# A change to a kernel

A Trainium2 kernel in raw Bass. Each change is traced through the code before it is run; then its result is given, and at the end why.

## The inputs

From the reference program:

~~~python
D_MODEL = 1024
BATCH = 1
SEQ = 512
DEPTH = 2
GRID_W = 64
CTX_LEN = 256
N_MIXERS = 2
N_MLA_LAYERS = (DEPTH + 1) // 2
N_CONV_LAYERS = DEPTH // 2
MLA_HEADS = 8
QK_NOPE = 128
QK_ROPE = 64
QK_DIM = QK_NOPE + QK_ROPE
V_DIM = 128
Q_LORA = 384
KV_LORA = 256
ROPE_FREQS = QK_ROPE // 4
ROPE_THETA = 10000.0
ATTN_SCALE = QK_DIM ** -0.5
Q_BLOCK = 128
CONV_WIDTH = 3
N_EXPERTS = 16
EC_CAPACITY = 2
D_EXPERT = 1024
EPS = 1e-6
ADA_INIT = 0.5
kernel_name = "hybrid_mla_shortconv_ecmoe_dit"
_drawn_inputs = setup_inputs
def setup_inputs(seed: int = 0) -> dict:
    key = jax.random.key(seed)
    ks = jax.random.split(key, 24)
    def nrm(k, shape, scale):
        return jax.random.normal(k, shape, jnp.float32) * scale
    return {
        "x": nrm(ks[0], (BATCH, SEQ, D_MODEL), 1.0),
        "c": nrm(ks[1], (BATCH, D_MODEL), 1.0),
        "ctx": nrm(ks[2], (BATCH, CTX_LEN, D_MODEL), 1.0),
        "c_ctx": nrm(ks[3], (D_MODEL,), 1.0),
        "norm_mix": 1.0 + nrm(ks[4], (DEPTH, D_MODEL), 0.1),
        "norm_ffn": 1.0 + nrm(ks[5], (DEPTH, D_MODEL), 0.1),
        "ada_w": nrm(ks[6], (DEPTH, D_MODEL, 6 * D_MODEL), ADA_INIT * D_MODEL ** -0.5),
        "ada_b": nrm(ks[7], (DEPTH, 6 * D_MODEL), 0.01),
        "mla_w_in": nrm(ks[8], (N_MLA_LAYERS, D_MODEL, Q_LORA + KV_LORA + QK_ROPE), D_MODEL ** -0.5),
        "mla_q_norm": 1.0 + nrm(ks[9], (N_MLA_LAYERS, Q_LORA), 0.1),
        "mla_w_qb": nrm(ks[10], (N_MLA_LAYERS, Q_LORA, MLA_HEADS * QK_DIM), Q_LORA ** -0.5),
        "mla_kv_norm": 1.0 + nrm(ks[11], (N_MLA_LAYERS, KV_LORA), 0.1),
        "mla_w_kvb": nrm(ks[12], (N_MLA_LAYERS, KV_LORA, MLA_HEADS * (QK_NOPE + V_DIM)), KV_LORA ** -0.5),
        "mla_q_gain": 1.0 + nrm(ks[13], (N_MLA_LAYERS, QK_DIM), 0.1),
        "mla_k_gain": 1.0 + nrm(ks[14], (N_MLA_LAYERS, QK_DIM), 0.1),
        "mla_w_out": nrm(ks[15], (N_MLA_LAYERS, MLA_HEADS * V_DIM, D_MODEL), (MLA_HEADS * V_DIM) ** -0.5),
        "conv_w_in": nrm(ks[16], (N_CONV_LAYERS, D_MODEL, 3 * D_MODEL), D_MODEL ** -0.5),
        "conv_w": nrm(ks[17], (N_CONV_LAYERS, CONV_WIDTH, D_MODEL), CONV_WIDTH ** -0.5),
        "conv_w_out": nrm(ks[18], (N_CONV_LAYERS, D_MODEL, D_MODEL), D_MODEL ** -0.5),
        "router_w": nrm(ks[19], (DEPTH, D_MODEL, N_EXPERTS), D_MODEL ** -0.5),
        "exp_w_gate": nrm(ks[20], (DEPTH, N_EXPERTS, D_MODEL, D_EXPERT), D_MODEL ** -0.5),
        "exp_w_up": nrm(ks[21], (DEPTH, N_EXPERTS, D_MODEL, D_EXPERT), D_MODEL ** -0.5),
        "exp_w_down": nrm(ks[22], (DEPTH, N_EXPERTS, D_EXPERT, D_MODEL), D_EXPERT ** -0.5),
    }
def setup_inputs(seed=0):
    import zlib
    import numpy as np
    out = dict(_drawn_inputs(seed))
    spreads = {}
    factors = {'ctx': 4.267,
     'ada_b': 3.113,
     'mla_q_norm': 8.0,
     'mla_kv_norm': 5.673,
     'mla_q_gain': 8.0,
     'mla_k_gain': 8.0,
     'norm_ffn': 4.217}
    for name, (base, spread) in spreads.items():
        noise = np.random.default_rng([zlib.crc32(name.encode()), seed]).standard_normal(out[name].shape)
        drawn = base * np.exp(spread * noise) if base else spread * noise
        out[name] = __import__('jax').numpy.asarray(drawn.astype(out[name].dtype))
    for name, factor in factors.items():
        out[name] = (out[name] * factor).astype(out[name].dtype)
    return out
~~~

## The kernel

This version passes the check below. Parts that the changes do not touch are left out, as marked.

~~~python
from contextlib import ExitStack
import numpy as np
import concourse.bass as bass
from concourse import mybir
F32 = mybir.dt.float32
U32 = mybir.dt.uint32
ALU = mybir.AluOpType
ACT = mybir.ActivationFunctionType
AX = mybir.AxisListType
P = 128
BANK = 512
GRID_W = 64
ROPE_THETA = 10000.0
EPS = 1e-6
EC_CAPACITY = 2
# ... lines 16 to 18 left out
    def link(self, ins):
        self.n = self.n + 1
        ins.then_inc(self.sem, 1)
        self.eng.wait_ge(self.sem, self.n)
# ... lines 23 to 25 left out
def build(nc, x, c, ctx, c_ctx, norm_mix, norm_ffn, ada_w, ada_b, mla_w_in, mla_q_norm, mla_w_qb,
          mla_kv_norm, mla_w_kvb, mla_q_gain, mla_k_gain, mla_w_out, conv_w_in, conv_w, conv_w_out,
          router_w, exp_w_gate, exp_w_up, exp_w_down, ident_in, rope_in, tok_in, out):
    _, T, D = x.shape
    CX = ctx.shape[1]
    KEYS = CX + T
    KC = D // P
    XT, CT = T // P, CX // P
    NT = XT + CT
    QL, KVL = mla_q_norm.shape[1], mla_kv_norm.shape[1]
    QC, KVC = QL // P, KVL // P
    QK = mla_q_gain.shape[1]
# ... lines 38 to 40 left out
    HEADS = mla_w_qb.shape[2] // QK
    PAIRS = HEADS // 2
    LAT = mla_w_in.shape[2]
    VD = mla_w_kvb.shape[2] // HEADS - NOPE
    E, FF = exp_w_gate.shape[1], exp_w_gate.shape[3]
    CAP = EC_CAPACITY * T // E
    SCALE = float(QK) ** -0.5
    HALF = D // 2
# ... lines 49 to 53 left out
    assert VD == P and D == FF == 2 * BANK and T == BANK and CAP * 2 == P and D == KC * P and LAT == QL + KVL + ROPE
    es = ExitStack()
    with es:
# ... lines 57 to 61 left out
        W = sb("work", 24576)
        PS = es.enter_context(nc.psum_tensor("ps", [P, 8, BANK], F32))
# ... lines 64 to 71 left out
        ident = sb("ident", P)
# ... lines 73 to 97 left out
        lists = [[W[0:E, lo + step * n:lo + step * n + P] for n in range(7)] for lo, step in ((19456, P), (16384, T))]
# ... lines 99 to 121 left out
        first_ada = [view((R[0], W)[u // 2], (u % 2) * 2 * GROUP, 2, GROUP) for u in range(FIRST_LOADS)]
        w_in = view(R[2], 0, KC, LAT)
        hT = view(R[1], 0, KC, KEYS)
        junk_in = view(R[1], 6144, D)
        pT = [view(R[0], j * 3072, NT, T) for j in range(2)]
        pT_both = R[0][:, 0:6144].rearrange("p (j a b) -> p j a b", j=2, b=T)
        sqq = view(R[0], 6144, XT, QK)
        sqk = view(R[0], 6144, NT, NOPE)
        q_rot = view(R[0], 7680, XT, 2 * ROPE)
        rtmp = [R[0][:, 6912 + m * 256:7168 + m * 256] for m in range(3)] + [R[1][:, 7936:8192]]
        oT = view(R[1], 0, HEADS, T)
        kr_s = view(R[1], 7168, NT, 2 * ROPE)
        mla_out = [view(R[2], h * KC * BANK, KC, BANK) for h in range(2)]
        ada_buf = [view(R[2], h * 2 * GROUP, 2, GROUP) for h in range(2)]
        ada_acc = R[0][:, 0:GROUP]
        ada_slice = [R[0][:, m * GROUP:(m + 1) * GROUP] for m in (1, 2, 3)]
        gate_w = [view(R[2], h * 4 * D, 4, D) for h in range(2)]
        SLOT = 4 * FF
        SLOT_AT = [(W, 0), (W, SLOT), (W, 2 * SLOT), (R[1], SLOT), (R[0], 0), (R[0], SLOT), (R[1], 0), (R[2], 0), (R[2], SLOT), (W, 20480)]
        ORDER = [list(range(10)), [7, 8, 0, 1, 2, 4, 3, 6, 5, 9]]
        SLOTS = len(SLOT_AT)
        slot_rows = [view(t, lo, 4, FF) for t, lo in SLOT_AT]
        slot_cols = [view(t, lo, KC, HALF) for t, lo in SLOT_AT]
        CONV_SLOT = {(1, 0): 6, (2, 0): 7, (0, 0): 8, (1, 1): 0, (2, 1): 1, (0, 1): 2}
# ... lines 146 to 151 stand in the diff
            before = n // SLOTS + 1
            if L == 0:
                return before
            sl = slot_of(L, n)
            return before + sum(slot_of(0, m) == sl for m in range(CHUNKS)) + (sl in CONV_SLOT.values()) + (sl in OUT_SLOT)
        def last_use(sl):
            return max(m for m in range(CHUNKS) if slot_of(0, m) == sl)
        def conv_loads(sl):
            return 1 + sum(slot_of(0, m) == sl for m in range(CHUNKS))
        hT1 = slot_cols[HT1_SLOT]
        xnc = view(W, 16384, XT, D)
        zT = view(W, 16384, KC, T)
        c_sb = view(W, 20480, 2, T)
        u_pad = view(W, 21504, 2, T + 2)
        p1_sb = view(gate_ffn, 0, 2, T // 2)
        u2_sb, u3_sb, u4_sb = (view(W, lo, T // 2) for lo in (22532, 22788, 24068))
        SUMS_AT = SLOT_AT[SUMS_SLOT]
        h_sums = [view(SUMS_AT[0], SUMS_AT[1] + n * 2 * T, KC // 2, T // 2) for n in range(3)]
        w_sums = [[view(t, lo, KC // 2, P) for t, lo in at] for at in (
            ((SUMS_AT[0], SUMS_AT[1] + 6 * T), (SUMS_AT[0], SUMS_AT[1] + 7 * T), (ada_part[0], 0)),
            ((W, 23044), (W, 23556), (ada_part[1], 0)))]
        TRIPLES = 12
        PART = (1, 2, 0)
# ... lines 175 to 180 left out
        def halves_of(u):
# ... lines 182 to 184 left out
            lo, hi = slice(0, KC // 2), slice(KC // 2, KC)
# ... lines 186 to 214 left out
        half_in = [sem(f"half_in{n}") for n in range(3)]
        slot_in = [sem(f"slot_in{n}") for n in range(SLOTS)]
# ... lines 217 to 244 left out
        cst_ps, cst_ok, slots_f, slots_T, slots_ready = (sem(n) for n in ("cst_ps", "cst_ok", "slots_f", "slots_T", "slots_ready"))
        (used, half_used, tok_ok, xs_in0, xs_in1, xs_T, xs_mod, silu_ok, hid_ok, hid_T, hidT_ok,
         y_ok, pick_ok, spread, added) = layer_sems(
            "used", "half_used", "tok_ok", "xs_in0_", "xs_in1_", "xs_T", "xs_mod",
# ... lines 249 to 274 left out
        def _(sp):
# ... lines 276 to 285 left out
            def load_mix_bias(L):
                sp.dma_start(gate_mix, ada_b[L:L + 1, 2 * D:3 * D].to_broadcast([P, D])).then_inc(misc_in, 16)
            def load_ffn_bias(L):
                for h in range(2):
                    sp.dma_start(gate_ffn[64 * h:64 * h + 64, :],
                                  ada_b[L:L + 1, 5 * D + HALF * h:5 * D + HALF * (h + 1)].to_broadcast([64, HALF])
# ... lines 292 to 297 left out
            for h in range(2):
                sp.dma_start(rope_gain[:, h, :], (mla_q_gain, mla_k_gain)[h][:, NOPE:QK].to_broadcast([P, ROPE])).then_inc(misc_in, 16)
# ... lines 300 to 315 left out
                             ).then_inc(gate_in[h], 16)
            for n in range(UNITS):
                if n == GATE_AT:
                    for h in range(2):
                        sp.wait_ge(unit_mm, GATE_AT - 1 + h)
                        load_gate(0, h)
                    sp.wait_ge(gate_added, 5)
                elif n == GATE_AT + 1:
                    sp.wait_ge(gate_mm, 1)
                elif n >= 2:
                    sp.wait_ge(unit_mm, n - 1)
                c, kp = unit_of(n)
                (L, lo), (other, _) = GROUPS[c]
                for kk in range(2):
                    rows, buf = slice((2 * kp + kk) * P, (2 * kp + kk + 1) * P), ada_buf[n % 2][:, kk, :]
                    if L == other:
                        sp.dma_start(buf, ada_w[L, rows, lo * D:lo * D + GROUP]).then_inc(unit_in[n % 2], 16)
                    else:
                        sp.dma_start(buf.rearrange("p (l n) -> p l n", l=2), ada_w[:, rows, lo * D:(lo + 1) * D].rearrange("l p n -> p l n")
                                     ).then_inc(unit_in[n % 2], 16)
            def load_chunk(L, n):
                w, half = (exp_w_gate, exp_w_up, exp_w_down)[n % 6 // 2], n % 2
                dst = slot_rows[slot_of(L, n)]
                src = w[L, n // 6][half * HALF:(half + 1) * HALF, :].rearrange("(p m) n -> p m n", m=4)
# ... lines 340 to 345 stand in the diff
            def load_ring(L):
                for n in range(SLOTS, CHUNKS):
                    if n in SPLIT:
                        sp.wait_ge(half_used[L], n - SLOTS + 1)
                    else:
                        sp.wait_ge(used[L], n - SLOTS + 1)
                    load_chunk(L, n)
            sp.wait_ge(proj, 10 * PAIRS)
            load_chunk(0, 0)
            load_chunk(0, 1)
            for h, done in ((0, mixw_in[0]), (1, out_half_in)):
                sp.wait_ge(unit_mm, UNITS - 1 + h)
                sp.dma_start(mla_out[h], mla_w_out[0, :, h * BANK:(h + 1) * BANK].rearrange("(k p) n -> p k n", p=P)
                             ).then_inc(done, 16)
            sp.wait_ge(pv_done, HEADS)
            sp.dma_start(acc, x[0].rearrange("(t p) d -> p t d", p=P)).then_inc(xres_in, 16)
            sp.wait_ge(krs_ready, PAIRS)
            for n in (2, 3, 4, 5, 9):
                load_chunk(0, n)
            sp.wait_ge(mo_done[0], nth(XT - 1, 0))
            load_chunk(0, 7)
            sp.wait_ge(mo_done[0], 2 * XT)
            load_chunk(0, 6)
            sp.wait_ge(x_new[0], 2 * XT)
# ... lines 370 to 372 left out
            def load_conv(m, h):
                sl = CONV_SLOT[m, h]
                sp.dma_start(slot_cols[sl], conv_w_in[0, :, m * D + h * HALF:m * D + (h + 1) * HALF].rearrange("(k p) n -> p k n", p=P)
                             ).then_inc(slot_in[sl], 16)
# ... lines 377 to 379 left out
            def load_out(h):
                sp.dma_start(slot_cols[OUT_SLOT[h]], conv_w_out[0, :, h * HALF:(h + 1) * HALF].rearrange("(k p) n -> p k n", p=P)
                             ).then_inc(slot_in[OUT_SLOT[h]], 16)
# ... lines 383 to 414 left out
        def _(pe):
            mm, tr = nc.tensor.matmul, nc.tensor.transpose
            def ada_slices(bank, src, k0, first, last_k):
                for kk in range(2):
                    for g in range(4):
                        last = mm(PS[32 * g:32 * g + 32, bank, :], cond_T[:, k0 + kk, :], src[:, kk, g * BANK:(g + 1) * BANK],
# ... lines 421 to 425 left out
            def slices_sum():
                pe.wait_ge(slice_added, KC)
                for g in range(4):
                    last = mm(PS[32 * g:32 * g + 32, ADA_BANK, :], ones.to_broadcast([P, 32]), ada_acc[:, g * BANK:(g + 1) * BANK],
                              start=True, stop=True)
                last.then_inc(ada_main, 1)
            def gate_sum(L, acc_w, bank):
                pe.wait_ge(gate_added, KC * (L + 1))
                for h in range(2):
                    last = mm(PS[64 * h:64 * h + 64, bank, :], ones.to_broadcast([P, 64]), acc_w[:, h * HALF:(h + 1) * HALF],
                              start=True, stop=True)
                last.then_inc(gate_mm, 1)
            def ada_collect(c):
                first = GROUPS[c][0][1]
                sums = ada_part[c % 2]
                for q in range(4):
                    cols = sums[:, q * P:(q + 1) * P] if first == 0 else quarter(sums, q)
                    last = tr(PS[:, MOD_BANK[c], q * P:(q + 1) * P], cols, ident)
                if first == 2:
                    for h in range(2):
                        last = mm(PS[:, GATE_BANKS[c][h], :], ident[:, 32 * h:32 * h + 1].to_broadcast([P, P]), sums,
# ... lines 447 to 450 left out
            tr(PS[:, 7, 0:2 * KC], cond_rows[0:2 * KC, :], ident[0:2 * KC, 0:2 * KC]).then_inc(setup_T, 1)
            def input_T(g):
# ... lines 453 to 459 left out
                for q in range(4):
                    k, t = (g, CT + q) if g < KC else (2 * (g - KC) + q // 2, q % 2)
                    last = tr(PS[:, b, q * P:(q + 1) * P], rows_in[:, t, k * P:(k + 1) * P], ident)
# ... lines 463 to 470 left out
            tr(PS[:, 7, P:P + NR], vec_rows[0:NR, :], ident[0:NR, 0:NR])
            for m in range(4):
                last = tr(PS[:, 7, 2 * P + 16 * m:2 * P + 16 * m + NFR], quarter(ffn_rows[0:NFR, :], m), ident[0:NFR, 0:NFR])
# ... lines 474 to 501 left out
            def low_rank_T(n):
# ... lines 503 to 505 left out
                if TILES[n] >= CT:
                    for q in range(QC):
                        tr(PS[:, 0, q * P:(q + 1) * P], lat[:, n % 2, q * P:(q + 1) * P], ident)
                for q in range(KVC):
                    last = tr(PS[:, 1, q * P:(q + 1) * P], lat[:, n % 2, QL + q * P:QL + (q + 1) * P], ident)
# ... lines 511 to 553 left out
            def turn(n, groups):
# ... lines 555 to 561 left out
                for g in groups:
# ... lines 563 to 586 left out
                    for q, src in enumerate(srcs[g]):
                        last = tr(PS[:, 4 + g % 2, q * P:(q + 1) * P], src, ident)
                    last.then_inc(trn, 1)
            def pair(i):
# ... lines 591 to 610 left out
                def probs_T(t):
                    for n, (b, parts) in enumerate(PT_PARTS):
# ... lines 613 to 616 left out
                        elif n == 2:
                            if t == XT - 1:
                                pe.wait_ge(oT_ready, 2 * i + 1)
                            elif ahead:
                                pe.wait_ge(proj_a, 5 * i + 6 + t)
                            elif t == 0:
# ... lines 623 to 628 left out
                        for c, (j, q) in enumerate(parts):
                            last = tr(PS[:, b, c * P:(c + 1) * P], prob[:, j, q * P:(q + 1) * P], ident)
                        last.then_inc(pT_done, 1)
                def values(m):
                    if m == 1:
                        pe.wait_ge(oT_ready, 2 * i + 1)
                    elif ahead:
# ... lines 636 to 713 left out
            def mixer_out(L):
# ... lines 715 to 734 left out
                def rows(t, h):
# ... lines 736 to 738 left out
                    elif L == 0:
                        pe.wait_ge(pT_a, 8 * PAIRS)
                        pe.wait_ge(pT_d, XT * PAIRS)
                    for q in range(4):
                        last = tr(PS[:, 4 + h, q * P:(q + 1) * P], quarter(acc[:, t, :], 4 * h + q), ident)
# ... lines 744 to 768 left out
                def fold_constant():
                    pe.wait_ge(cst_ok, 3 * L + 1)
                    mm(PS[:, 6, 2 * P + E:2 * P + 2 * E], cst.to_broadcast([P, P]), fold, start=True, stop=True).then_inc(cst_ps, 1)
                def gates_T(t):
# ... lines 773 to 775 left out
                    tr(PS[0:E, 7, 0:P], aff[:, t, :], ident).then_inc(affT_ps, 1)
# ... lines 777 to 808 left out
                logits(2, 0)
                product(2, 1, range(0, 4))
                rows(3, 0)
                product(2, 1, range(4, 8))
                logits(3, 0)
                product(3, 1, range(0, 2))
                rows(2, 1)
                product(3, 1, range(2, 4))
                logits(2, 1)
                product(3, 1, range(4, 6))
                fold_logits(2)
                product(3, 1, range(6, 8))
                rows(3, 1)
                logits(3, 1)
                fold_logits(3)
                gates_T(2)
                gates_T(3)
                if L == 0:
                    pe.wait_ge(pT_a, 8 * PAIRS)
                    pe.wait_ge(pT_d, XT * PAIRS)
                    pe.wait_ge(unit_added, UNITS)
                    pe.wait_ge(sq, XT)
                    ada_collect(PAIRS - 1)
                    ada_collect(PAIRS)
# ... lines 833 to 845 stand in the diff
                        last = tr(PS[:, 2, q * P:(q + 1) * P], quarter(xs, q), ident)
                    last.then_inc(xs_T[L], 1)
                def halves(bank, lhsT, n0):
# ... lines 849 to 858 stand in the diff
                                          slot_rows[sl][:, m, h * BANK:(h + 1) * BANK],
                                          start=j == 0 and m == 0, stop=j == 1 and m == 3)
                            if m == 1 and n < len(SPLIT):
                                last.then_inc(half_used[L], 1)
                        last.then_inc(used[L], 1)
                def spread_rows(e, r):
                    if r == 0:
                        pe.wait_ge(y_ok[L], e + 1)
                        pe.wait_ge(pick_ok[L], e + 1)
                    if 2 * e + r >= 1:
                        pe.wait_ge(added[L], XT * e + 2 * r)
                    for t in (2 * r, 2 * r + 1):
                        for h in range(2):
                            last = mm(PS[:, 4 + 2 * (t % 2) + h, :], pick[64 * h:64 * h + 64, t * P:(t + 1) * P],
                                      y_s[64 * h:64 * h + 64, :], start=True, stop=True)
# ... lines 874 to 880 stand in the diff
                    if e >= 1:
                        spread_rows(e - 1, 0)
                        pe.wait_ge(hid_ok[L], e)
# ... lines 884 to 891 stand in the diff
                        last = tr(PS[:, 3, q * P:(q + 1) * P], quarter(hid, q), ident)
# ... lines 893 to 899 stand in the diff
                for t in range(XT):
                    pe.wait_ge(added[L], XT * (E - 1) + max(t - 1, 0))
                    for h in range(2):
                        last = mm(PS[:, 4 + 2 * (t % 2) + h, :], pick[64 * h:64 * h + 64, t * P:(t + 1) * P],
                                  y_s[64 * h:64 * h + 64, :], start=True, stop=True)
                    last.then_inc(spread[L], 1)
            mixer_out(0)
            experts(0)
            def conv_T(t):
                for g in range(KC):
                    last = tr(PS[:, 4 * (t // 2) + g // 2, (2 * (g % 2) + t % 2) * P:(2 * (g % 2) + t % 2 + 1) * P],
                              xnc[:, t, g * P:(g + 1) * P], ident)
                    if t % 2 and g % 2:
                        last.then_inc(inT, 1)
            def conv_product(u, q):
                A11, A12, A21, A22 = halves_of(u)
                S1, S2, S4 = w_sums[u % 2]
                T1, T2, T4 = h_sums
                lo, hi, t0, t1 = slice(0, KC // 2), slice(KC // 2, KC), slice(0, T // 2), slice(T // 2, T)
                left, right = {
                    "P1": (A11, hT1[:, lo, t0]), "P2": (A12, hT1[:, hi, t0]), "P6": (S2, T2), "P7": (A21, hT1[:, lo, t1]),
                    "P4": (A22, T4), "P5": (S1, T1), "P3": (S4, hT1[:, hi, t1])}[q]
                n = product_no(u, q) - 1
                if n >= 8:
# ... lines 924 to 933 left out
            def first_product(u):
                sl = CONV_SLOT[PART[u % 3], u // 6]
                pe.wait_ge(slot_in[sl], 16 * conv_loads(sl))
# ... lines 937 to 968 left out
        def _(act):
# ... lines 970 to 973 left out
            act.dma_start(ident, ident_in).then_inc(cond_in, 16)
# ... lines 975 to 980 left out
            for lo, src in vecs:
                act.dma_start(vec_rows[lo:lo + src.shape[0], :], src).then_inc(vec_in, 16)
# ... lines 983 to 1019 left out
            def take(n, s):
                act.wait_ge(proj, 10 * n + s + 1)
                dst = qtok[:, s, :] if s < XT else kvtoks[n % 2][:, s - XT, :]
                f(dst, PS[:, 6, 0:dst.shape[1]], ACT.Copy).then_inc(proj_a, 1)
# ... lines 1024 to 1037 left out
            def take_T(n, g):
# ... lines 1039 to 1041 left out
                elif g == 2:
                    ins = f(qTr, PS[:, 4, :], ACT.Copy)
                elif g == 4:
# ... lines 1045 to 1182 left out
        def _(dve):
# ... lines 1184 to 1190 left out
            v.tensor_reduce(fold, ident.rearrange("p (g r) -> p r g", g=4)[:, 0:E, :], AX.X, ALU.add)
# ... lines 1192 to 1205 left out
            def col(lo, n, m, t=vec):
                return t[:, lo:lo + n].unsqueeze(2).to_broadcast([P, n, m])
            def ada_take(c):
                dve.wait_ge(ada_sum, c + 1)
                sums = PS[:, MOD_BANK[c], :].rearrange("p (q r) -> p q r", q=4)
                for g in range(4):
                    (L, n), half = GROUPS[c][g // 2], g % 2
                    m, kind = n // 3, n % 3
                    if kind < 2:
                        last = v.tensor_tensor(modv[L][m][:, kind, 4 * half:4 * half + 4, :], sums[:, :, 32 * g:32 * g + 2],
                                               col((16, V_ADA)[m == 0] + 16 * L + KC * kind + 4 * half, 4, 2, (ffn_vec, vec)[m == 0]),
                                               ALU.add)
                    else:
# ... lines 1219 to 1221 left out
                        last = v.tensor_tensor(row, PS[:, GATE_BANKS[c][half], :], row, ALU.add)
                last.then_inc(ada_out, 1)
                for L, n in GROUPS[c]:
                    m = n // 3
                    if n % 3 == 1:
                        dve.wait_ge(ada_out, c + 1)
                        v.scalar_tensor_tensor(out=scl[L][m], in0=modv[L][m][:, 1], scalar=1.0,
                                               in1=col((0, V_NM)[m == 0] + KC * L, KC, 2, (ffn_vec, vec)[m == 0]), op0=ALU.add,
# ... lines 1230 to 1232 left out
            for g in range(1, KC, 2):
                dve.wait_ge(inT, g + 1)
                v.tensor_scalar(hT[:, g, CX:KEYS], PS[:, T_BANKS[g % 6], :], scl[0][0][:, g, 0:1], modv[0][0][:, 0, g, 0:1],
                                ALU.mult, ALU.add).then_inc(inT_d, 1)
            def take_context(g):
                dve.wait_ge(inT, g + 1)
                for q in range(2):
                    k = 2 * (g - KC) + q
                    last = v.tensor_scalar(hT[:, k, 0:CX], PS[:, 6 + g % 2, q * CX:(q + 1) * CX],
                                           scl[0][0][:, k, 1:2], modv[0][0][:, 0, k, 1:2], ALU.mult, ALU.add)
# ... lines 1243 to 1269 left out
            def add_slice(k):
# ... lines 1271 to 1273 left out
                else:
                    dve.wait_ge(slice_added, k)
                    ins = v.scalar_tensor_tensor(out=ada_acc, in0=ada_slice[k % 3], scalar=cond_T[:, k, 0:1], in1=ada_acc,
                                                 op0=ALU.mult, op1=ALU.add)
# ... lines 1278 to 1291 left out
            def turn_krot():
                dve.wait_ge(misc_in, 16 * 11)
                own.link(v.tensor_tensor(krot, kraw, rope_gain[:, 1:2, :].to_broadcast([P, NT, ROPE]), ALU.mult))
# ... lines 1295 to 1304 left out
                own.link(v.tensor_tensor(r4[:, :, :, 1, :], tm[0], tm[1], ALU.add))
                v.tensor_copy(krot[:, CT:NT, :], kraw[:, CT:NT, :]).then_inc(krot_ready, 1)
                dve.wait_ge(krot_ready, 1)
            def take(n, s):
                dve.wait_ge(proj, 10 * n + s + 1)
                dst = qtok[:, s, :] if s < XT else kvtoks[n % 2][:, s - XT, :]
                v.tensor_copy(dst, PS[:, 7, 0:dst.shape[1]]).then_inc(proj_d, 1)
            def add_gate(L, k):
# ... lines 1313 to 1317 left out
                else:
                    dve.wait_ge(gate_added, KC * L + k)
                    ins = v.scalar_tensor_tensor(out=gate_mix if L == 1 and k == KC - 1 else rows, in0=rows, scalar=cond_T[:, k, 0:1],
                                                 in1=gate_w[(k - 1) // 4][:, (k - 1) % 4, :], op0=ALU.mult, op1=ALU.add)
                ins.then_inc(gate_added, 1)
            def take_gate(L, bank):
                dve.wait_ge(gate_mm, L + 1)
                v.tensor_tensor(gate_ffn, PS[:, bank, :], gate_ffn, ALU.add)
            def add_unit(n):
# ... lines 1327 to 1332 left out
                else:
                    dve.wait_ge(unit_added, n)
                    ins = v.tensor_tensor(sums, PS[:, UNIT_BANK[n], :], sums, ALU.add)
# ... lines 1336 to 1338 left out
            def sum_q(n, m):
                dve.wait_ge(sq_ready, 4 * n + m + 1)
                v.tensor_reduce(smal[:, 12 + 4 * m:16 + 4 * m], sqq, AX.X, ALU.add).then_inc(ss_ready, 1)
            def turn_q(n):
                dve.wait_ge(sq_ready, 4 * n + 2)
                v.tensor_tensor(qr, qr, rope_gain[:, 0:1, :].to_broadcast([P, 8, ROPE]), ALU.mult).then_inc(qg_ready, 1)
# ... lines 1345 to 1352 left out
            def sum_k(n, m):
                ss = smal[:, 6 * m:6 * m + 6]
                dve.wait_ge(sq_ready, 4 * n + 3 + m)
                own.link(v.tensor_reduce(ss, sqk, AX.X, ALU.add))
                v.tensor_tensor(ss.rearrange("p (t h) -> p t h", h=2), ss.rearrange("p (t h) -> p t h", h=2),
                                stat[:, 32 + 3 * m:35 + 3 * m].unsqueeze(2).to_broadcast([P, 3, 2]), ALU.add).then_inc(ss_ready, 1)
            def scale(n):
# ... lines 1360 to 1363 left out
                v.tensor_tensor(kk, kk, smal[:, 32:44].unsqueeze(2).to_broadcast([P, 2 * NT, NOPE]), ALU.mult).then_inc(kn_ready, 1)
                own.link(v.tensor_scalar(smal[:, 52:60], smal[:, 44:52], -SCALE, None, ALU.mult))
                own.link(v.tensor_scalar(smal[:, 44:52], smal[:, 44:52], SCALE, None, ALU.mult))
            def take_T(n, g):
# ... lines 1368 to 1370 left out
                elif g == 3:
                    ins = v.tensor_copy(kT[:, 0, 0:BANK], PS[:, 5, :])
                elif g == 5:
# ... lines 1374 to 1459 left out
            def router_part(L):
                A = scl[L][1]
                affT = affTs[L]
                rows_v, rows_f, rows_d, slots_i, slots_v, tops, numbers = lists[L]
                rows_m = slots_v
                top_v = [tops[:, n * CAP:(n + 1) * CAP] for n in range(2)]
                top_i = [numbers[:, n * CAP:(n + 1) * CAP].bitcast(U32) for n in range(2)]
                def add_mix(t, h):
                    cols = slice(h * HALF, (h + 1) * HALF)
# ... lines 1469 to 1475 left out
                    v.tensor_tensor(row, prod, row, ALU.add).then_inc(x_new[L], 1)
# ... lines 1477 to 1485 left out
                def gates(t):
                    dve.wait_ge(lg_done, XT * L + t + 1)
                    dve.wait_ge(r_ok, XT * L + t + 1)
                    own.link(v.scalar_tensor_tensor(out=lg, in0=PS[:, 6, 2 * P:2 * P + E], scalar=stat[:, 8 + t:9 + t], in1=lg_const,
                                                    op0=ALU.mult, op1=ALU.add))
# ... lines 1491 to 1499 left out
                def best(n, r0, r1):
# ... lines 1501 to 1503 left out
                    for r in range(r0, r1):
# ... lines 1505 to 1507 left out
                        if r < CAP // 8 - 1:
# ... lines 1509 to 1513 left out
                v.tensor_tensor(router[L], router[L], A[:, :, 0:1].to_broadcast([P, KC, E]), ALU.mult).then_inc(cst_ok, 1)
# ... lines 1515 to 1540 left out
                best(0, 6, 7)
                gates(2)
                add_mix(3, 1)
                own.link(v.max(top_v[0][:, CAP - 8:CAP], affT[:, 0:2 * P]))
                weigh(2)
                take_xT(3)
                v.max_index(top_i[0][:, CAP - 8:CAP], top_v[0][:, CAP - 8:CAP], affT[:, 0:2 * P])
                take_parts(3)
                root(3)
                gates(3)
                take_gates(2)
                rev = slice(CAP - 1, None, -1)
                v.tensor_copy(pair_of(rows_v), top_v[0][:, rev].unsqueeze(1).to_broadcast([E, 2, CAP]))
                for h in range(2):
                    last = v.tensor_scalar(rows_f[:, h * CAP:(h + 1) * CAP], top_i[0][:, rev], 2.0, float(h), ALU.mult, ALU.add)
                weigh(3)
                take_gates(3)
                best(1, 0, CAP // 8)
                for h in range(2):
                    v.tensor_scalar(slots_i[:, h * CAP:(h + 1) * CAP], top_i[1], 2.0, float(4 * P + h), ALU.mult, ALU.add)
                late = top_v[1].unsqueeze(1).to_broadcast([E, 2, CAP])
                own.link(v.tensor_tensor(pair_of(rows_m), pair_of(rows_v), late, ALU.is_ge))
                own.link(v.tensor_tensor(rows_d, rows_f, slots_i, ALU.subtract))
                own.link(v.tensor_tensor(rows_d, rows_d, rows_m, ALU.mult))
# ... lines 1565 to 1572 stand in the diff
                    dve.wait_ge(misc_in, 16 * 14)
                    dve.wait_ge(gate_mm, 2)
                    own.link(v.tensor_tensor(gate_ffn, PS[:, GATE_BANK, :], gate_ffn, ALU.add))
                if L == 0:
                    ada_take(PAIRS - 1)
                    ada_take(PAIRS)
                    dve.wait_ge(mod_ready, 4)
            def experts(L):
# ... lines 1581 to 1591 stand in the diff
                    else:
                        dve.wait_ge(spread[L], 2 * e)
                    v.tensor_scalar(pick, tok_ids, row_f[:, e:e + 1], None, ALU.is_equal).then_inc(pick_ok[L], 1)
                def add_rows(e, r):
                    dve.wait_ge(spread[L], 2 * e + r + 1)
                    for t in (2 * r, 2 * r + 1):
                        row = acc[:, t, :].rearrange("p (a b) -> p a b", a=2)
                        b = 4 + 2 * (t % 2)
                        v.tensor_tensor(row, PS[:, b:b + 2, :], row, ALU.add).then_inc(added[L], 1)
                modulate(0, 0)
                pick_rows(0)
                for e in range(E):
                    if e >= 1:
                        add_rows(e - 1, 0)
                    dve.wait_ge(silu_ok[L], e + 1)
                    dve.wait_ge(used[L], 6 * e + 4)
                    if e >= 1:
                        dve.wait_ge(hid_T[L], e)
                    v.tensor_tensor(hid, hid, PS[:, 1, :], ALU.mult).then_inc(hid_ok[L], 1)
                    if e < E - 1:
                        modulate(e + 1, (e + 1) % 2)
                    if e >= 1:
                        add_rows(e - 1, 1)
                        pick_rows(e)
                    dve.wait_ge(used[L], 6 * e + 6)
                    v.scalar_tensor_tensor(out=y_s, in0=PS[:, 2, :], scalar=gate_e[:, e:e + 1],
                                           in1=gate_ffn, op0=ALU.mult, op1=ALU.mult).then_inc(y_ok[L], 1)
            def add_last(L, t):
                dve.wait_ge(spread[L], 2 * (E - 1) + t + 1)
                row = acc[:, t, :].rearrange("p (a b) -> p a b", a=2)
                b = 4 + 2 * (t % 2)
                v.tensor_tensor(row, PS[:, b:b + 2, :], row, ALU.add).then_inc(added[L], 1)
            def normalize(t):
                dve.wait_ge(x_final, t + 1)
                own.link(v.reciprocal(stat[:, 8 + t:9 + t], stat[:, 8 + t:9 + t]))
                v.tensor_scalar(xnc[:, t, :], acc[:, t, :], stat[:, 8 + t:9 + t], None, ALU.mult).then_inc(xn_in, 1)
            router_part(0)
            experts(0)
            def take_conv(half):
                for g in range(KC // 2):
                    dve.wait_ge(inT, 12 + 4 * half + g // 2 + 1)
                    v.tensor_scalar(hT1[:, g, half * T // 2:(half + 1) * T // 2],
                                    PS[:, 4 * half + g // 2, (g % 2) * T // 2:(g % 2 + 1) * T // 2],
                                    scl[1][0][:, g, 0:1], modv[1][0][:, 0, g, 0:1], ALU.mult, ALU.add).then_inc(inT_d, 1)
            def weight_sums(u):
                sl = CONV_SLOT[PART[u % 3], u // 6]
                A11, A12, A21, A22 = halves_of(u)
                S1, S2, S4 = w_sums[u % 2]
                dve.wait_ge(slot_in[sl], 16 * conv_loads(sl))
                if u >= 2:
# ... lines 1642 to 1647 stand in the diff
                T1, T2, T4 = h_sums
                lo, hi, t0, t1 = slice(0, KC // 2), slice(KC // 2, KC), slice(0, T // 2), slice(T // 2, T)
                dve.wait_ge(inT_d, 16)
                v.tensor_tensor(T1, hT1[:, lo, t1], hT1[:, lo, t0], ALU.subtract).then_inc(h_summed, 1)
                dve.wait_ge(inT_a, 3 * KC // 2)
                dve.wait_ge(h_summed, 1)
                v.tensor_tensor(T2, hT1[:, hi, t1], T1, ALU.subtract).then_inc(h_summed, 1)
                v.tensor_tensor(hT1[:, lo, t1], hT1[:, hi, t1], hT1[:, lo, t1], ALU.subtract).then_inc(h_summed, 1)
                dve.wait_ge(h_summed, 2)
                v.tensor_tensor(T4, hT1[:, hi, t0], T2, ALU.subtract).then_inc(h_summed, 1)
            def taps(u, half):
                n = tiles_of(u)[half]
                w3 = [vec[:, V_CONV + m * KC + n:V_CONV + m * KC + n + 1] for m in range(3)]
                own.link(v.tensor_scalar(zT[:, n, :], u_pad[:, half, 0:T], w3[0], None, ALU.mult))
                for m in (1, 2):
                    own.link(v.scalar_tensor_tensor(out=zT[:, n, :], in0=u_pad[:, half, m:T + m], scalar=w3[m], in1=zT[:, n, :],
                                                    op0=ALU.mult, op1=ALU.add))
            def join(u):
                m, (a, b) = PART[u % 3], tiles_of(u)
                t0, t1 = slice(0, T // 2), slice(T // 2, T)
                rows = [u_pad[:, n, 1:T + 1] if m == 2 else c_sb[:, n, :] for n in range(2)]
                prod = {q: PS[:, bank_of(u, q), 0:T // 2] for q in LATE}
                def c11():
                    dve.wait_ge(conv_mm, product_no(u, "P2"))
                    dve.wait_ge(p1_copied, u + 1)
                    v.tensor_tensor(rows[0][:, t0], prod["P2"], p1_sb[:, u % 2, :], ALU.add).then_inc(joined, 1)
# ... lines 1674 to 1677 left out
                v.tensor_tensor(u2_sb, prod["P6"], p1_sb[:, u % 2, :], ALU.add).then_inc(joined, 1)
# ... lines 1679 to 1682 left out
                v.tensor_tensor(u3_sb, prod["P7"], u2_sb, ALU.add).then_inc(joined, 1)
                dve.wait_ge(conv_mm, product_no(u, "P5"))
                dve.wait_ge(joined, join_no(u, "U3"))
                v.tensor_tensor(rows[1][:, t1], prod["P5"], u3_sb, ALU.add).then_inc(joined, 1)
                v.tensor_tensor(u4_sb, prod["P5"], u2_sb, ALU.add).then_inc(joined, 1)
                if u >= 2:
                    c11()
                if m == 0:
                    taps(u, 1)
                dve.wait_ge(conv_mm, product_no(u, "P4"))
                v.tensor_tensor(rows[1][:, t0], prod["P4"], u3_sb, ALU.add).then_inc(joined, 1)
                if m != 1:
                    dve.wait_ge(joined, join_no(u, "C21"))
                    dst = zT[:, b, :] if m == 0 else rows[1]
                    v.tensor_tensor(dst, c_sb[:, 1, :], dst, ALU.mult)
                if m == 0:
                    v.tensor_tensor(zT[:, a, t0], c_sb[:, 0, t0], zT[:, a, t0], ALU.mult).then_inc(z_ready, 1)
                dve.wait_ge(conv_mm, product_no(u, "P3"))
                dve.wait_ge(joined, join_no(u, "U4"))
                v.tensor_tensor(rows[0][:, t1], prod["P3"], u4_sb, ALU.add).then_inc(joined, 1)
                if m != 1:
                    dve.wait_ge(joined, join_no(u, "C12"))
                if m == 2:
# ... lines 1706 to 1719 stand in the diff
            for n in range(2):
                v.memset(u_pad[:, n, 0:1], 0.0)
                own.link(v.memset(u_pad[:, n, T + 1:T + 2], 0.0))
            weight_sums(1)
            for u in range(TRIPLES):
                join(u)
                if u + 2 < TRIPLES:
                    weight_sums(u + 2)
                if u in (5, 8):
                    if u == 8:
                        dve.wait_ge(w_scaled, 2 * KC)
                    for m in range(4):
                        add_gate(1, 4 * (u == 8) + m)
            router_part(1)
            experts(1)
            for t in range(XT):
                add_last(1, t)
        @block.gpsimd
        def _(pool):
            g = nc.gpsimd
            own = Chain(pool, pool_step)
            pool.wait_ge(krot_ready, 1)
            def pair(i):
# ... lines 1743 to 1749 left out
                g.tensor_tensor(o5[:, :, :, 1, :], t8[0], t8[1], ALU.add).then_inc(qrot_p, 1)
                pool.wait_ge(rk_ready, i + 1)
                g.tensor_tensor(kr_s.rearrange("p t (h n) -> p t h n", h=2),
                                krot.unsqueeze(2).to_broadcast([P, NT, 2, ROPE]),
                                smal[:, 32:44].rearrange("p (t h) -> p t h", h=2).unsqueeze(3).to_broadcast([P, NT, 2, ROPE]),
# ... lines 1755 to 1757 left out
            def experts(L):
# ... lines 1759 to 1769 left out
                for e in range(E):
                    gather(e)
                    if e == 1:
                        for h in range(2):
                            pool.dma_start(tok_ids[64 * h:64 * h + 64, :], tok_in[h:h + 1, :].to_broadcast([64, T])
# ... lines 1775 to 1777 left out
            for h in (1, 0):
                sl = OUT_SLOT[h]
                pool.wait_ge(slot_in[sl], 16 * (conv_loads(sl) + (sl in CONV_SLOT.values())))
# ... lines 1781 to 1793 left out
def kernel(**inputs):
# ... lines 1795 to 1798 left out
    host["ident"] = np.eye(P, dtype=np.float32)
    host["rope"] = rope_tables(host["x"].shape[1], (host["mla_q_gain"].shape[1] - P) // 4)
    host["tok"] = 2 * np.arange(host["x"].shape[1], dtype=np.float32)[None, :] + np.arange(2, dtype=np.float32)[:, None]
    arrays, args = {}, []
    for name, a in host.items():
        arrays[f"in_{name}_dram"] = a
        args.append(nc.dram_tensor(f"in_{name}_dram", a.shape, mybir.dt.from_np(a.dtype), kind="ExternalInput").ap())
    args.append(nc.dram_tensor("out_0_dram", host["x"].shape, F32, kind="ExternalOutput").ap())
# ... lines 1807 to 1809 left out
~~~

## The check

Each version is built for the chip and then run in the instruction-level simulator with its race detector on. The run must end, and the outputs must be finite and agree with the reference within bounds. A version can fail by a data race, a semaphore race, a deadlock, NaN or inf, wrong values, a read of memory that it has not written, or a refusal by the build. The simulator fills memory that was never written with NaN and refuses most reads of bytes that still belong to an earlier tile. The race detector takes semaphore waits and drains, with what follows from them, as order. Queue order serves between TensorE's matmuls and transposes, except in the row-tile case below; on another engine it does not order a compute instruction's write after an earlier compute instruction's read, whatever the distance. It also counts as data races, when nothing orders them, two engines on one PSUM bank and 32-partition quadrant, reads included; two matmuls from different row tiles of one tiling mode into one bank and quadrant; and two Pool instructions in which different Q7 cores both read or both write the same 16 partitions, the cores being counted from each operand's start partition. A wait on an engine's compute instruction covers its earlier compute instructions. Most reads of SBUF or PSUM bytes last written under another tensor's name are refused, padding included.

## Change 1, to the kernel above

~~~diff
--- before.py
+++ after.py
@@ -146,6 +146,7 @@
         OUT_SLOT, HT1_SLOT, SUMS_SLOT = (6, 5), 3, 4
         CHUNKS = 6 * E
         SPLIT = [SLOTS, SLOTS + 1, SLOTS + 2]
+        LAST_UP = CHUNKS - 3
         def slot_of(L, n):
             return ORDER[L][n % SLOTS]
         def loads_of(L, n):
@@ -340,6 +341,9 @@
                 if n in SPLIT:
                     sp.dma_start(dst[:, 0:2, :], src[:, 0:2, :]).then_inc(half_in[n - SLOTS], 16)
                     sp.wait_ge(used[L], n - SLOTS + 1)
+                    sp.dma_start(dst[:, 2:4, :], src[:, 2:4, :]).then_inc(slot_in[slot_of(L, n)], 16)
+                elif n == LAST_UP:
+                    sp.dma_start(dst[:, 0:2, :], src[:, 0:2, :]).then_inc(half_in[0], 16)
                     sp.dma_start(dst[:, 2:4, :], src[:, 2:4, :]).then_inc(slot_in[slot_of(L, n)], 16)
                 else:
                     sp.dma_start(dst, src).then_inc(slot_in[slot_of(L, n)], 16)
@@ -833,13 +837,13 @@
                 else:
                     gate_sum(1, gate_mix, GATE_BANK)
                 pe.wait_ge(slots_f, L + 1)
-                tr(PS[:, 7, 0:E], lists[L][3], ident[0:E, 0:E])
+                tr(PS[:, 7, 0:E], lists[L][3], ident[0:E, 0:E]).then_inc(slots_T, 1)
                 tr(PS[:, 7, E:2 * E], lists[L][4], ident[0:E, 0:E]).then_inc(slots_T, 1)
             def experts(L):
                 def rows_T(e):
                     pe.wait_ge((xs_in0, xs_in1)[e % 2][L], 16 * (e // 2) + 16)
                     if e >= 1:
-                        pe.wait_ge(xs_mod[L], e)
+                        pe.wait_ge(xs_mod[L], e + 1)
                     if e >= 2:
                         pe.wait_ge(y_ok[L], e - 1)
                     for q in range(4):
@@ -849,10 +853,16 @@
                     for j in range(2):
                         n = n0 + j
                         sl = slot_of(L, n)
+                        if n == LAST_UP:
+                            spread_rows(E - 2, 1)
                         for m in range(4):
-                            if m == 0 and n in SPLIT:
-                                pe.wait_ge(half_in[n - SLOTS], 16 * (L + 1))
-                            elif m == 0 or m == 2 and n in SPLIT:
+                            if n == 0 and m % 2 == 0:
+                                pe.wait_ge(xs_mod[L], m // 2 + 1)
+                            if m == 0 and n == LAST_UP:
+                                pe.wait_ge(half_in[0], 16 * (2 * L + 2))
+                            elif m == 0 and n in SPLIT:
+                                pe.wait_ge(half_in[n - SLOTS], 16 * (2 * L + 1 if n == SLOTS else L + 1))
+                            elif m == 0 or m == 2 and (n in SPLIT or n == LAST_UP):
                                 pe.wait_ge(slot_in[sl], 16 * loads_of(L, n))
                             for h in range(2):
                                 last = mm(PS[64 * h:64 * h + 64, bank, :], lhsT[:, m * P + 64 * j:m * P + 64 * j + 64],
@@ -874,7 +884,8 @@
                     last.then_inc(spread[L], 1)
                 rows_T(0)
                 for e in range(E):
-                    pe.wait_ge(xs_mod[L], e + 1)
+                    if e >= 1:
+                        pe.wait_ge(xs_mod[L], e + 2)
                     if e >= 1:
                         pe.wait_ge(silu_ok[L], e)
                     halves(0, xsT[:, e % 2, :], 6 * e)
@@ -884,8 +895,9 @@
                     halves(1, xsT[:, e % 2, :], 6 * e + 2)
                     if e < E - 1:
                         rows_T(e + 1)
+                    if 1 <= e < E - 1:
+                        spread_rows(e - 1, 1)
                     if e >= 1:
-                        spread_rows(e - 1, 1)
                         pe.wait_ge(hidT_ok[L], e)
                     pe.wait_ge(hid_ok[L], e + 1)
                     for q in range(4):
@@ -893,7 +905,7 @@
                     last.then_inc(hid_T[L], 1)
                     pe.wait_ge(hidT_ok[L], e + 1)
                     if e < E - 1:
-                        pe.wait_ge(xs_mod[L], e + 2)
+                        pe.wait_ge(xs_mod[L], e + 3)
                     halves(2, hidT, 6 * e + 4)
                 pe.wait_ge(y_ok[L], E)
                 pe.wait_ge(pick_ok[L], E)
@@ -1565,8 +1577,9 @@
                 v.tensor_tensor(pair_of(slots_v), pair_of(rows_v), late, ALU.max)
                 own.link(v.tensor_tensor(slots_i, slots_i, rows_d, ALU.add))
                 dve.sem_inc(slots_f, 1)
-                dve.wait_ge(slots_T, L + 1)
+                dve.wait_ge(slots_T, 2 * L + 1)
                 v.tensor_copy(row_no, PS[:, 7, 0:E]).then_inc(slots_ready, 1)
+                dve.wait_ge(slots_T, 2 * L + 2)
                 v.tensor_copy(row_f, PS[:, 7, 0:E])
                 v.tensor_copy(gate_e, PS[:, 7, E:2 * E])
                 if L == 1:
@@ -1581,11 +1594,15 @@
                 A, B = scl[L][1], modv[L][1]
                 def modulate(e, s):
                     dve.wait_ge(xs_T[L], e + 1)
-                    a = A[:, :, 0].rearrange("p (h q) -> p q h", h=2).unsqueeze(3).to_broadcast([P, 4, 2, CAP])
-                    b = B[:, 0, :, 0].rearrange("p (h q) -> p q h", h=2).unsqueeze(3).to_broadcast([P, 4, 2, CAP])
+                    a = A[:, :, 0].rearrange("p (h q) -> p q h", h=2)
+                    b = B[:, 0, :, 0].rearrange("p (h q) -> p q h", h=2)
                     rows_m = xsT[:, s, :].rearrange("p (q h m) -> p q h m", q=4, h=2)
-                    own.link(v.tensor_tensor(rows_m, PS[:, 2, :].rearrange("p (q h m) -> p q h m", q=4, h=2), a, ALU.mult))
-                    v.tensor_tensor(rows_m, rows_m, b, ALU.add).then_inc(xs_mod[L], 1)
+                    rows_s = PS[:, 2, :].rearrange("p (q h m) -> p q h m", q=4, h=2)
+                    for part in (slice(0, 2), slice(2, 4)) if e == 0 else (slice(0, 4),):
+                        shape = [P, part.stop - part.start, 2, CAP]
+                        own.link(v.tensor_tensor(rows_m[:, part], rows_s[:, part], a[:, part, :].unsqueeze(3).to_broadcast(shape), ALU.mult))
+                        v.tensor_tensor(rows_m[:, part], rows_m[:, part], b[:, part, :].unsqueeze(3).to_broadcast(shape), ALU.add
+                                        ).then_inc(xs_mod[L], 1)
                 def pick_rows(e):
                     if e == 0:
                         dve.wait_ge(tok_ok[L], 16 * 2)
@@ -1642,6 +1659,8 @@
                     dve.wait_ge(conv_mm, product_no(u - 2, "P3"))
                 v.tensor_tensor(S1, A21, A22, ALU.add)
                 own.link(v.tensor_tensor(A21, A11, A21, ALU.subtract))
+                if u == 0:
+                    normalize(XT - 1)
                 own.link(v.tensor_tensor(S2, S1, A11, ALU.subtract))
                 v.tensor_tensor(S4, A12, S2, ALU.subtract).then_inc(w_summed, 1)
             def row_sums():
@@ -1706,14 +1725,14 @@
                     own.link(v.tensor_tensor(rows[0], rows[0], c_sb[:, 0, :], ALU.mult))
                 elif m == 0:
                     v.tensor_tensor(zT[:, a, t1], c_sb[:, 0, t1], zT[:, a, t1], ALU.mult).then_inc(z_ready, 1)
-            for t in range(XT - 1):
-                add_last(0, t)
+            add_last(0, 0)
+            add_last(0, 1)
             normalize(0)
             normalize(1)
-            add_last(0, XT - 1)
+            add_last(0, 2)
+            take_conv(0)
+            add_last(0, 3)
             normalize(2)
-            take_conv(0)
-            normalize(XT - 1)
             weight_sums(0)
             take_conv(1)
             row_sums()
~~~

### Trace

1. Hunks in order.
 - `LAST_UP = CHUNKS - 3` = 93 is added.
 - `load_chunk`: n = 93 is loaded in two DMAs, which raise `half_in[0]` and `slot_in`.
 - `mixer_out`: the first list transpose into bank 7 now raises `slots_T` as well.
 - `rows_T`: the `xs_mod` wait rises from e to e+1.
 - `halves`: `spread_rows(E - 2, 1)` is placed before n = 93, with new waits on `xs_mod` for n = 0 and on `half_in`.
 - PE `experts`: `xs_mod` waits become e+2 (only e >= 1) and e+3; `spread_rows(e - 1, 1)` runs only for 1 <= e < E-1.
 - DVE `router_part`: `slots_T` waits are 2L+1 before `row_no`, and 2L+2 before `row_f` and `gate_e`.
 - `modulate`: for e = 0 it works in two parts, with two `xs_mod` increments.
 - `weight_sums(0)`: `normalize(3)` goes inside.
 - Tail of layer 0: `add_last`, `normalize` and `take_conv` are reordered.

2. `half_in[0]` counts. SLOTS = 10, so SPLIT = 10, 11, 12. Layer 0 raises it to 16 (n = 10) and 32 (n = 93); layer 1 raises it to 48 and 64. The waits are `16 * (2 * L + 1 if n == SLOTS else L + 1)` = 16, 48 for n = 10, and `16 * (2 * L + 2)` = 32, 64 for n = 93. Could the n = 93 increments satisfy the n = 10 wait? The load of 93 follows `sp.wait_ge(used[L], n - SLOTS + 1)`, that is `used` >= 84, long after PE consumed chunk 10. Layer 1's n = 10 load follows `half_used[1]`, raised after layer 0 finished. The counts agree and the increments are ordered.

3. Slot of n = 93. In layer 0 it is ORDER[0][3] = 3; in layer 1, ORDER[1][3] = 1. `slot_in` is still raised once by 16 per chunk, so `loads_of` is unchanged. Rows m = 0, 1 are covered by `half_in[0]`, rows 2, 3 by the `slot_in` wait at m = 2. Chunk 83, the earlier user of the slot, is finished at `used` = 84. Both halves are waited on before PE counts `used` 94, so later writers of slot 3 (`hT1`) come after both.

4. `xs_mod` counts. `modulate(0)` gives 1 and 2; `modulate(e)` ends at e+2.
 - e = 0: `halves` waits 1 at m = 0 and 2 at m = 2. `rows_T(1)` waits 2, so both parts have read bank 2. Before `halves(2, ...)` the wait is 3, after `modulate(1)` read bank 2.
 - e = 7: `rows_T(8)` waits 9 (`modulate(7)` done), the later wait is 10 (`modulate(8)` done).
 - e = 15: the top wait is 17, the final value; there is no later wait.
 Part 0 writes `xsT` columns 0..255, part 1 columns 256..511. PE at m = 0, 1 reads `m * P` up to 255. The sets are disjoint, and bank 0, where PE writes, is not bank 2. The slices of `a` are [P,2,2] broadcast to [P,2,2,64], which matches `rows_m[:, part]`. Any waiters on `xs_mod` in left-out lines cannot be judged.

5. Moved `spread_rows`. For e = 15, `halves(1, ..., 92)` reaches j = 1, n = 93, and calls `spread_rows(14, 1)`. It waits `added` >= 4*14 + 2 = 58. DVE reaches 58 with `add_rows(14, 0)`, which needs `spread` 29 from `spread_rows(14, 0)`, issued earlier in the same e. Does DVE need `used` 94 first? Only after `add_rows(14, 0)`, so no cycle. It writes banks 6 and 7, while the open sums are in bank 1. `spread` reaches 30 as `add_rows(14, 1)` expects. For e = 1..14 the old place is kept, and the `hidT_ok` wait stays for all e >= 1.

6. `slots_T` counts: layer 0 gives 1, 2 and layer 1 gives 3, 4. DVE waits 1, 2 and 3, 4. Both source lists are complete at `slots_f`, so the values are right and no hang follows.

7. What bank does the early reader touch? PE now runs, back to back:
 `tr(PS[:, 7, 0:E], lists[L][3], ...).then_inc(slots_T, 1)`
 `tr(PS[:, 7, E:2 * E], lists[L][4], ...).then_inc(slots_T, 1)`
 DVE runs `dve.wait_ge(slots_T, 2 * L + 1)` and then `v.tensor_copy(row_no, PS[:, 7, 0:E])`. At L = 0 the wait passes at 1, which the first transpose gives. The second transpose writes columns 16..31 of bank 7 on all 128 partitions; the copy reads columns 0..15 of bank 7 on all 128 partitions.

8. Does a line order these two? Between the two transposes PE has no wait, so the write does not follow the copy. The copy's only new wait is at 1, so it does not follow the write; `dve.wait_ge(slots_T, 2 * L + 2)` stands after the copy. Disjoint columns do not help: the Trainium skill's PSUM page says that a TensorE write and a VectorE read on one bank and quadrant collide even at disjoint columns, and that guarding must go by bank and quadrant. Before the change the single increment sat on the second transpose, and the wait for it covered both. The pair is now unordered in all four quadrants, in layer 0 and again in layer 1 (wait 3 against increment 4).

9. Layer 0 tail. PE's last loop needs `added` 60, 60, 61, 62; `add_last(0, 0)` and `add_last(0, 1)` give 61, 62, so PE passes t = 3. `take_conv(0)` waits `inT` 13..16, from t = 1, which rests on `normalize(0)` and `normalize(1)`; both stand earlier. `conv_T(2)` writes banks 4..7, and `add_last(0, 3)` reads 6 and 7; `normalize(2)` stands after that read, so a PE wait on the third `xn_in` would close it. The wait itself is in left-out lines.

10. `normalize(3)` inside `weight_sums(0)` writes `stat[:, 11]` and `xnc` tile 3 (W 19456..20479), neither used by the sums. It comes before `take_conv(1)`, which needs `inT` 17..20. The link on A21 still covers S1 before S2. No cycle shows here.

11. Weighing. The ring, `xs_mod`, `spread` and tail changes trace clean in the printed lines. The split `slots_T` signal leaves a bank 7 read by VectorE and a bank 7 write by TensorE with no order either way. This is met in layer 0's router, before any of the expert changes, and does not depend on timing for a detector that works from order. The forecast is a data race of the PSUM bank kind.

Verdict before the run: it fails with a data race (chance of passing: 4 in 100).

### Result

The version failed with a data race.

~~~text
PsumBankConflict: PSUM bank conflict (core 0): DVE READ(ps) and the earlier PE WRITE(ps) both use PSUM bank 7, partitions 0-31, and nothing orders them: the earlier instruction is PE instruction #1095 and engine DVE is only synchronized with PE instructions through #1094.
Prior Instruction I-2140 :  PE Matmult out=[dt.float32@ps_set+3600:[[4096, 128], [1, 16]]] in=[dt.float32@ident_set:[[128, 16], [1, 16]], dt.float32@work_set+19968:[[24576, 16], [1, 128]]] start_tensor_calc=True stop_tensor_calc=True is_transpose=True tile_size=(32, 128) tile_position=(0, 0)  update:S[slots_T]++1
Current Instruction I-7228 : DVE TensorCopy wait:S[slots_T]>=1 out=[dt.uint32@row_no_set:[[16, 128], [1, 16]]] in=[dt.float32@ps_set+3584:[[4096, 128], [1, 16]]]  update:S[slots_ready]++1
~~~

## Trying a fix

Steps 7 and 8 found this fault: I-2140 is the second `tr` at L = 0, bank 7 columns 16 to 31; I-7228 is the `row_no` copy, released at `slots_T` >= 1. A PE wait on `slots_ready` between the transposes orders both layers and keeps the early copy.

~~~diff
--- before.py
+++ after.py
@@ -839,4 +839,5 @@
                 pe.wait_ge(slots_f, L + 1)
                 tr(PS[:, 7, 0:E], lists[L][3], ident[0:E, 0:E]).then_inc(slots_T, 1)
+                pe.wait_ge(slots_ready, L + 1)
                 tr(PS[:, 7, E:2 * E], lists[L][4], ident[0:E, 0:E]).then_inc(slots_T, 1)
             def experts(L):
~~~

The second transpose now follows the `row_no` copy, and the later copies follow that transpose through `2 * L + 2`. The copy needs only the first transpose, so no cycle arises. The count `L + 1` assumes one `slots_ready` increment per layer, as printed. The main risk is a second fault hidden behind this one, likely in the reordered tail or in left-out `xs_mod` waiters; the printed counts there agree. Chance of passing: 84 in 100.

The patched version passed the check.

The run confirms that the wait on `slots_ready` removes the reported conflict and leaves no other that the check finds; the patched version was not run on a chip. It cures the fault: the second transpose now follows the `row_no` copy, and the early copy stays. What is given up is the overlap of that copy with the second transpose, which the bank rule forbids. The run tested all hunks together, so none is proven alone.

## Why change 1 failed

The deciding rule, stated by the check and by the Trainium skill's PSUM page, goes by bank and 32-partition quadrant, not by column. Before the change the only increment stood on the second transpose, and a wait on an engine's compute instruction covers its earlier compute instructions, so both writes preceded all three copies.

A chip could be harmed (not run). The PSUM page says that a TensorE write overlapping a VectorE read there raises `PSUM_COLLISION`, mostly with wrong data read. How often these two short accesses would overlap is not measured.

The trace in hindsight. The forecast was right; steps 7 and 8 decided it.

Three side numbers are false.
- Step 5, "It writes banks 6 and 7": `spread_rows(14, 1)` runs t = 2 and 3, so `4 + 2 * (t % 2) + h` gives banks 4 to 7. The sums in bank 1 stay clear.
- Step 9, "`take_conv(0)` waits `inT` 13..16": g runs 0 to 3, so the waits are 13 and 14.
- Step 10, "which needs `inT` 17..20": the waits are 17 and 18.

Step 4 left other `xs_mod` waiters, and step 9 a PE wait, to left-out lines. The patched version keeps those changes and passes, which settles these doubts for the simulator only.

To carry over. When a semaphore increment is moved or split so that one engine may reach PSUM earlier, check which accesses of another engine to the same bank and 32-partition quadrant, reads included, are no longer ordered with it; disjoint columns do not separate them.
